# A change to a kernel

A Trainium2 kernel in raw Bass. Each change is traced through the code before it is run; then its result is given, and at the end why.

## The inputs

From the reference program:

~~~python
D_MODEL = 1024
BATCH = 1
SEQ = 1024
DEPTH = 1
DEC_BATCH = 8
DEC_SEQ = 8
PAST_LEN = 1024
PAGE_SIZE = 128
C_CONV = D_MODEL // 2
HEAD_DIM = 64
N_HEADS = D_MODEL // (2 * HEAD_DIM)
N_KV_HEADS = N_HEADS // 2
GROUP = N_HEADS // N_KV_HEADS
N_IDX_HEADS = 16
IDX_DIM = 64
TOPK_MAX = 256
Q_BLOCK = 128
CONV_WIDTH = 31
ROPE_THETA = 500000.0
ROPE_FRACTION = 4
D_MIX = C_CONV + N_HEADS * HEAD_DIM
D_FF = -(-(8 * D_MODEL) // (3 * 256)) * 256
IN_SPLIT_SIZES = (C_CONV, C_CONV, N_HEADS * HEAD_DIM, N_KV_HEADS * HEAD_DIM,
                  N_KV_HEADS * HEAD_DIM, N_IDX_HEADS * IDX_DIM, IDX_DIM)
D_IN = sum(IN_SPLIT_SIZES) + N_IDX_HEADS
kernel_name = 'hymba_conformer_dsa_decoder_step'
_drawn_inputs = setup_inputs
def setup_inputs(seed: int = 0) -> dict:
    key = jax.random.key(seed)
    ks = jax.random.split(key, 24)
    f32 = jnp.float32
    n_pages = PAST_LEN // PAGE_SIZE
    n_used = DEC_BATCH * n_pages
    n_pool = n_used + n_used // 4
    def nrm(k, shape, scale=1.0):
        return jax.random.normal(k, shape, f32) * scale
    page_table = jax.random.permutation(ks[0], n_pool)[:n_used].reshape(DEC_BATCH, n_pages).astype(jnp.int32)
    return {
        'x_prompt': nrm(ks[1], (BATCH, SEQ, D_MODEL)),
        'x_sample': nrm(ks[2], (DEC_BATCH, DEC_SEQ, D_MODEL)),
        'cache_k': nrm(ks[3], (DEPTH, n_pool, PAGE_SIZE, N_KV_HEADS, HEAD_DIM)),
        'cache_v': nrm(ks[4], (DEPTH, n_pool, PAGE_SIZE, N_KV_HEADS, HEAD_DIM)),
        'cache_idx_k': nrm(ks[5], (DEPTH, n_pool, PAGE_SIZE, IDX_DIM)),
        'state_conv': nrm(ks[6], (DEPTH, DEC_BATCH, CONV_WIDTH - 1, C_CONV), 0.5),
        'page_table': page_table,
        'attn_norm_g': 1.0 + nrm(ks[7], (DEPTH, D_MODEL), 0.1),
        'w_in': nrm(ks[8], (DEPTH, D_MODEL, D_IN), D_MODEL ** -0.5),
        'q_norm_g': 1.0 + nrm(ks[9], (DEPTH, HEAD_DIM), 0.1),
        'k_norm_g': 1.0 + nrm(ks[10], (DEPTH, HEAD_DIM), 0.1),
        'conv_dw_w': nrm(ks[11], (DEPTH, CONV_WIDTH, C_CONV), CONV_WIDTH ** -0.5),
        'conv_dw_b': nrm(ks[12], (DEPTH, C_CONV), 0.01),
        'conv_ln_g': 1.0 + nrm(ks[13], (DEPTH, C_CONV), 0.1),
        'conv_ln_b': nrm(ks[14], (DEPTH, C_CONV), 0.01),
        'w_out': nrm(ks[15], (DEPTH, D_MIX, D_MODEL), D_MIX ** -0.5),
        'ffn_norm_g': 1.0 + nrm(ks[16], (DEPTH, D_MODEL), 0.1),
        'w_gate': nrm(ks[17], (DEPTH, D_MODEL, D_FF), D_MODEL ** -0.5),
        'w_up': nrm(ks[18], (DEPTH, D_MODEL, D_FF), D_MODEL ** -0.5),
        'w_down': nrm(ks[19], (DEPTH, D_FF, D_MODEL), D_FF ** -0.5),
    }
def setup_inputs(seed=0):
    import zlib
    import numpy as np
    out = dict(_drawn_inputs(seed))
    spreads = {}
    factors = {'q_norm_g': 5.734, 'conv_dw_b': 6.399, 'conv_ln_b': 8.0}
    for name, (base, spread) in spreads.items():
        noise = np.random.default_rng([zlib.crc32(name.encode()), seed]).standard_normal(out[name].shape)
        drawn = base * np.exp(spread * noise) if base else spread * noise
        out[name] = __import__('jax').numpy.asarray(drawn.astype(out[name].dtype))
    for name, factor in factors.items():
        out[name] = (out[name] * factor).astype(out[name].dtype)
    return out
~~~

## The kernel

This version passes the check below. Parts that the changes do not touch are left out, as marked.

~~~python
from contextlib import ExitStack
import numpy as np
import concourse.bass as bass
from concourse import mybir
F32 = mybir.dt.float32
F32R = mybir.dt.float32r
BF16 = mybir.dt.bfloat16
I32 = mybir.dt.int32
ALU = mybir.AluOpType
ACT = mybir.ActivationFunctionType
AX_X = mybir.AxisListType.X
P = 128
D = 1024
S = 1024
NS, TS = 8, 8
PAST, PAGE = 1024, 128
NPG = PAST // PAGE
C = 512
NH, NKV, HD = 8, 4, 64
NI, ID = 16, 64
TOPK = 256
W = 31
F = 2816
KT = D // P
CT = C // P
SR = NS * TS
ROWS = S + SR
NT = S // P + 1
SAMPLE = NT - 1
# ... lines 30 to 35 left out
KIW = ID + NI
# ... lines 37 to 39 left out
RMS_EPS, LN_EPS = 1e-6, 1e-5
RAW, SLOTS = 2, 6
N_KIW, N_U, N_QI, N_KV, N_Q, N_OUT, N_FFN = 0, 1, 9, 17, 21, 25, 33
FG = F // P // 2
BLOCKS = [(0, 384), (384, 768), (768, ROWS)]
ALL = [SAMPLE] + list(range(S // P))
# ... lines 46 to 48 left out
NB = len(BLOCKS)
# ... lines 50 to 63 left out
def rows_of(t):
    return SR if t == SAMPLE else P
def cols_of(t):
    return slice(t * P, t * P + rows_of(t))
# ... lines 68 to 75 left out
K_ID, K_TRI, K_COS, K_SIN = 0, P, 2 * P, 2 * P + NT * 16
# ... lines 77 to 84 left out
K_LB = K_LG + CT
K_IOTA = K_LB + CT
# ... lines 87 to 93 stand in the diff
    f[:, K_ID:K_ID + P] = np.eye(P)
    after = np.arange(P)[None, :] > np.arange(P)[:, None]
    f[:, K_TRI:K_TRI + P] = np.where(after, FAR, 0.0)
    half = HD // 8
# ... lines 98 to 119 left out
def decoder_program(nc, A, O):
    ctx = ExitStack()
    with ctx:
        def sb(name, shape, dt=F32):
            return ctx.enter_context(nc.sbuf_tensor(name, shape, dt))
        def sem(name):
            return ctx.enter_context(nc.semaphore(name))
        hi_t = sb("hi_t", [P, KT, ROWS], F32R)
        lo_t = sb("lo_t", [P, KT, ROWS], F32R)
        w_base = (nc.sbuf_base + 31) // 32 * 32
        w_hi = sb("w_hi", [P, SLOTS, D], F32R)
        w_lo = sb("w_lo", [P, SLOTS, D], F32R)
        w_raw = sb("w_raw", [P, RAW, D])
        kf = sb("kf", [P, K_END])
# ... lines 134 to 140 stand in the diff
        wi_tok = sb("wi_tok", [P, NT, NI])
        wts = sb("wts", [NI, SR])
        kin_t = sb("kin_t", [P, SR])
        m8 = sb("m8", [P, 8])
        ones = sb("ones", [P, P])
# ... lines 146 to 167 left out
        def at(name, off, shape, dt=F32):
# ... lines 169 to 180 stand in the diff
        qs_tok = at_w("qs_tok", (SLOTS - 1) * D * 4, [P, NI, 2 * ID], F32R)
# ... lines 182 to 187 left out
        kiw = at("kiw", 71200, [P, NT, KIW])
# ... lines 189 to 202 left out
        PU = W - 1
        u = at("u", 29216, [P, CT, PU + S])
# ... lines 205 to 211 stand in the diff
        y = at("y", 37952, [P, CT, ROWS])
        u_a = [at("u_a2", 29856, [P, PU + S]), at("u_a3", 55360, [P, PU + S])]
# ... lines 214 to 250 left out
        ps = ctx.enter_context(nc.psum_tensor("ps", [P, 8, 512], F32))
        def wide(b, n, r=slice(0, P)):
            return ps[r, b:b + -(-n // 512), :].rearrange("p a b -> p (a b)")[:, 0:n]
# ... lines 254 to 264 stand in the diff
        split_hi = sem("split_hi")
        split_lo = sem("split_lo")
# ... lines 267 to 271 left out
        pool_step = sem("pool_step")
        kiw_mm = sem("kiw_mm")
        kiw_left = sem("kiw_left")
        kiw_ps = sem("kiw_ps")
        kiw_evac = sem("kiw_evac")
# ... lines 277 to 309 left out
        u_mm = sem("u_mm")
        glu_sig = sem("glu_sig")
        glu_mul = sem("glu_mul")
# ... lines 313 to 391 left out
        ident = kf[:, K_ID:K_ID + P]
# ... lines 393 to 404 left out
            return mcnt[:, mask_at(t):mask_at(t) + (t + 1) * P]
# ... lines 406 to 412 stand in the diff
            j = NH * i + (h // 4) * 4 + (h % 2) * 2 + h // 2 % 2
# ... lines 414 to 426 left out
        def _(sp):
# ... lines 428 to 440 left out
            def load_unit(n):
                if n >= RAW:
                    sp.wait_ge(split_lo, n - RAW + 1)
                dst = w_raw[:, n % RAW, :]
                if n < N_U:
                    dst = dst[:, 0:KT * KIW].rearrange("p (k n) -> p k n", k=KT)
                elif N_U <= n < N_QI or n >= N_OUT:
                    dst = dst.rearrange("p (k n) -> p k n", k=KT)
# ... lines 449 to 471 stand in the diff
            for ct in range(CT):
                dst = us[:, ct, :].rearrange("p (b w) -> p b w", b=NS)[:, :, 0:PU]
                sp.dma_start(dst, A["state_t"][ct * P:(ct + 1) * P]).then_inc(u_state, 16)
            for n in range(4, 17):
                load_unit(n)
            sp.wait_ge(glu_mul, 3 * CT)
            sp.wait_ge(u_state, 16 * CT)
            sp.dma_start(u_scr[:, :, :], u[:, LATE:CT, :]).then_inc(u_out, 16)
            sp.dma_start(us_scr[:, :, :], us[:, :, :]).then_inc(u_out, 16)
# ... lines 481 to 486 left out
            sp.wait_ge(consts_in, 48)
# ... lines 488 to 583 left out
            for m in range(KT):
                sp.wait_ge(y_added, NDOWN * (FG - 1) + (1 + KT * (NB - 1) + m + 1))
                sp.dma_start(O["y_t"][m * P:(m + 1) * P, a:z], x1[:, m, a:z]).then_inc(stores, 16)
            sp.wait_ge(ki_out, 32)
            sp.wait_ge(stores, 16 * (4 + NB - 1 + KT))
        @block.gpsimd
        def _(pool):
            pool.memset(half_neg[:, :], -0.5).then_inc(pool_step, 1)
            pool.memset(ones[:, :], 1.0 / C).then_inc(consts_made, 1)
            def width(n):
                return KT * KIW if n == 0 else D
            def used(n):
# ... lines 596 to 602 stand in the diff
                return (w_used, 3 * c + i + 1) if i < 3 else (proj_done, BASE[c + 2])
            def split(n):
                w = width(n)
                pool.wait_ge(raw_in[n % RAW], 16 * (n // RAW + 1))
                if n >= SLOTS:
                    pool.wait_ge(*used(n - SLOTS))
                pool.tensor_copy(w_hi[:, n % SLOTS, 0:w], w_raw[:, n % RAW, 0:w]).then_inc(split_hi, 1)
# ... lines 610 to 622 stand in the diff
                pool.tensor_tensor(hk[:, 1, 0:m], hk[:, 0, 0:m], half_neg[:, 0:m], ALU.pow)
                pool.tensor_tensor(hk[0:SR, 1, m:], hk[0:SR, 0, m:], half_neg[0:SR, 0:NKV], ALU.pow).then_inc(head_rs, 1)
            def query_inverses(o):
# ... lines 626 to 631 left out
                else:
# ... lines 633 to 643 stand in the diff
            pool.memset(w_all[:, :, :], 0.0).then_inc(consts_made, 1)
            for i in range(NSEL):
                pool.wait_ge(qs_hi, i + 1)
                pool.tensor_tensor(qs_tok[:, :, ID:], qi_tok[:, i, :].rearrange("p (h d) -> p h d", d=ID),
                                   qs_tok[:, :, 0:ID].bitcast(F32), ALU.subtract).then_inc(qs_lo, 1)
# ... lines 649 to 660 left out
            for k in range(len(BLOCKS)):
# ... lines 662 to 670 left out
                pool.tensor_tensor(lnr[:, 3 * k:3 * k + 3], lnr[:, 3 * k:3 * k + 3], half_neg[:, 0:3],
                                   ALU.pow).then_inc(lnr_ready, 1)
# ... lines 673 to 680 left out
            pool.wait_ge(lnv_ready, NB + 1)
            pool.tensor_tensor(rs1[:, :], rs1[:, :], half_neg[:, 0:NT], ALU.pow).then_inc(lnr_ready, 1)
            def scale_silu(g, m):
                a, z = BLOCKS[m % 3]
# ... lines 685 to 691 stand in the diff
                        for m in range(3 * (j // 2), 3 * (j // 2) + 3):
# ... lines 693 to 703 left out
                    pool.tensor_tensor(w_lo[:, slot, :], w_raw[:, raw, :], w_hi[:, slot, :].bitcast(F32),
                                       ALU.subtract).then_inc(split_lo, 1)
# ... lines 706 to 708 left out
        def _(pe):
            def unit(n, k, width_):
                s = slice(k * width_, (k + 1) * width_)
                return w_hi[:, n % SLOTS, s], w_lo[:, n % SLOTS, s]
            def three(out, a_hi, a_lo, b_hi, b_lo, first, last):
# ... lines 714 to 729 stand in the diff
                b = 4 if t == SAMPLE else t
# ... lines 731 to 733 left out
            def project(c, n0, width_, evac):
                tiles = CHUNKS[c]
                groups = [tiles[0:1], [t for t in tiles[1:] if t < 4], [t for t in tiles[1:] if t >= 4]]
                per = KT // 4
                for gi, group in enumerate(groups):
                    if c == 1:
                        pe.wait_ge(glu_mul, 3 * CT if gi == 2 else 3 * CT - 2)
                    for t in group:
                        before = last_in_bank(c, t)
                        if before is not None:
                            pe.wait_ge(evac, before)
                    for k in range(KT):
                        n = n0 + k // per
                        if gi == 0 and k % per == 0:
                            pe.wait_ge(split_lo, n + 1)
# ... lines 749 to 761 left out
            def new_index_keys():
                pe.wait_ge(cst_ready, 2)
                pe.transpose(ps[0:ID, 0, 0:SR], kiw[0:SR, SAMPLE, 0:ID], ident[0:SR, 0:SR])
                pe.transpose(ps[0:NI, 0, SR:2 * SR], wi_tok[0:SR, SAMPLE, :], ident[0:SR, 0:SR]).then_inc(kin_ps, 1)
            def index_keys():
                pe.wait_ge(kin_ready, 3)
                pe.matmul(ps[:, 1, 0:SR], kf[0:NI, K_E:K_E + P], wts[:, :], start=True, stop=True).then_inc(wx_done, 1)
                for t in range(S // P):
                    out = ps[half_of(t // 4), 0, (t % 4) * P:(t % 4 + 1) * P]
                    if t < 4:
                        pe.transpose(out, kiw[:, t, 0:ID], ident)
# ... lines 773 to 812 stand in the diff
                pe.transpose(ps[0:PU, 0, ct * P:(ct + 1) * P], u_last[:, ct, 0:PU], ident)
                mm = pe.transpose(ps[0:SR, 1, ct * P:(ct + 1) * P], u_last[:, ct, PU:], ident)
# ... lines 815 to 1130 left out
            def row_scales():
                for t in range(NT):
                    a = BLOCKS[t // 3][0]
                    r = rows_of(t)
                    if t % 3 == 0:
                        pe.wait_ge(lnd_ready, NB + t // 3 + 1)
# ... lines 1137 to 1140 left out
            def gate_up(g, opening, c, gu):
                n = N_FFN + 2 * c + gu
                pe.wait_ge(split_lo, g * 6 + (n + 1))
                for j, (a, z) in enumerate(BLOCKS):
# ... lines 1145 to 1153 stand in the diff
                    mm.then_inc(up_mm if gu else gate_mm, 1)
# ... lines 1155 to 1158 left out
            def ffn_group(g, opening):
                for c in range(2):
                    for gu in range(2):
# ... lines 1162 to 1168 stand in the diff
                    for m in range(KT):
# ... lines 1170 to 1180 left out
        def _(act):
            steps = [0]
            def link(ins):
# ... lines 1184 to 1228 stand in the diff
                    act.wait_ge(qit_ps, 2 * i)
                act.activation(qs_tok[:, :, 0:ID], qi_tok[:, i, :].rearrange("p (h d) -> p h d", d=ID), ACT.Copy
# ... lines 1231 to 1236 left out
            def take_index_inputs(c, o):
# ... lines 1238 to 1240 left out
                act.activation(qi_tok[0:r, t - FIRST, (c - 1) * 512:c * 512],
                               ps[0:r, 4 if t == SAMPLE else t, :], ACT.Copy).then_inc(proj_evac, 1)
# ... lines 1243 to 1285 left out
            for odd in range(2):
                for bank in range(2):
                    src = ps[0:ID, 6 + bank, :].rearrange("p (h b o t) -> p o h b t", h=8, o=2, t=TS)[:, odd]
                    dst = qis_t[half_of(odd), :, 8 * bank:8 * bank + 8, :].rearrange(
# ... lines 1290 to 1294 left out
            for odd in range(2):
                src = ps[:, (2, 5)[odd], SR:2 * SR].rearrange("p (b o t) -> p o b t", o=2, t=TS)[:, odd]
                dst = rl_new[:, :].rearrange("p (b o t) -> p o b t", o=2, t=TS)[:, odd]
# ... lines 1298 to 1304 left out
            def take_keys_values(o):
                t = CHUNKS[3][o]
                r = rows_of(t)
                src = ps[0:r, 4 if t == SAMPLE else t, :]
# ... lines 1309 to 1425 left out
            def take_sample_outputs(pr):
                act.wait_ge(sot_ps, pr + 1)
                for hh in range(4):
                    kh, odd = hh // 2, hh % 2
                    src = ps[kh * HD:(kh + 1) * HD, 7, 384:512].rearrange(
                        "p (r a h t) -> p a r h t", r=2, a=2, h=4)[:, :, :, hh, :]
                    dst = mix_s[odd * HD:(odd + 1) * HD, :, :].rearrange(
# ... lines 1433 to 1489 left out
            with act.Fori(0, FG) as g:
                for c in range(2):
# ... lines 1492 to 1495 left out
                    for m in range(3 * c, 3 * c + 3):
# ... lines 1497 to 1500 left out
                        act.activation(f_hi[:, c, a:z], ff[:, m % 2, 0:z - a], ACT.Copy).then_inc(f_hi_ready, 1)
        @block.vector
        def _(dve):
            steps = [0]
            def link(ins):
# ... lines 1506 to 1528 stand in the diff
                link(dve.tensor_tensor(t2[:, :, 8:16], x[:, :, 0:8], sin[:, :, 8:16], ALU.mult))
                return dve.tensor_tensor(x[:, :, 0:16], t1, t2, ALU.add)
            def rope_tile(x, t, heads):
                r = rows_of(t)
                cos = kf[0:r, K_COS + 16 * t:K_COS + 16 * t + 16].unsqueeze(1).broadcast_to([r, heads, 16])
                sin = kf[0:r, K_SIN + 16 * t:K_SIN + 16 * t + 16].unsqueeze(1).broadcast_to([r, heads, 16])
# ... lines 1535 to 1550 stand in the diff
                sin = kf[0:r, K_SIN + 16 * t0:K_SIN + 16 * t1].rearrange("p (t d) -> p t d", d=16)
                ta, tb = (rt[0:r, i, 0:(t1 - t0) * 16].rearrange("p (h d) -> p h d", d=16) for i in range(2))
# ... lines 1553 to 1570 left out
            def sample_taps(ct, half):
# ... lines 1572 to 1575 left out
                rows = us_a[:, ct, :].rearrange("p (b w) -> p b w", b=NS)[:, bs, 0:TS]
# ... lines 1577 to 1580 left out
                dve.tensor_reduce(ys[:, bs, :], tap_p[:, :, :, :], AX_X, ALU.add).then_inc(stap_done, 1)
                if half == 1:
                    dve.wait_ge(stap_done, 3 * ct + 2)
                    dve.tensor_scalar(ys, ys, kf[:, K_CB + ct:K_CB + ct + 1], None, ALU.add).then_inc(stap_done, 1)
            def index_key_lows():
# ... lines 1586 to 1592 left out
                dve.wait_ge(consts_made, 2)
                for b in range(NS):
                    s = slice(b * TS, (b + 1) * TS)
                    ins = dve.tensor_tensor(w_all[:, b, s], ps[:, 1, s], kf[:, K_M + b * TS:K_M + (b + 1) * TS], ALU.mult)
# ... lines 1597 to 1615 stand in the diff
                conv_taps(U_TAPS[ct], U_TAPS[ct + 1])
# ... lines 1617 to 1632 left out
            for i in range(NSEL):
# ... lines 1634 to 1636 left out
                for h in range(NI):
# ... lines 1638 to 1640 left out
                    src = rl3[n % 3]
# ... lines 1642 to 1665 left out
            def largest_left(k, part):
# ... lines 1667 to 1670 left out
                if part == 0:
                    link(dve.tensor_scalar(place, work, s_hi[0:r, k:k + 1], None, ALU.is_gt, ALU.add,
                                           accum_out=s_cnt[0:r, k:k + 1]))
# ... lines 1674 to 1678 left out
            def halve(cols, here, there, base, counted):
# ... lines 1680 to 1690 left out
                for i in range(HALVINGS):
# ... lines 1692 to 1696 left out
                    for k in here:
                        work, place, r = select_tile(k)
                        ins = dve.tensor_scalar(count_place(k), work, s_mid[0:r, k:k + 1], None, ALU.is_lt, ALU.add,
                                                accum_out=s_cnt[0:r, k:k + 1])
# ... lines 1701 to 1911 left out
            def sample_queries():
                link(dve.memset(q_blk[:, :, :, :], 0.0))
                dve.wait_ge(qt_ready, QUERY_ORDER.index(SAMPLE) + 1)
                for h in range(NH):
                    part, hh = divmod(h, 4)
                    kh, j = hh // 2, 2 * part + h % 2
                    half = slice(kh * HD, (kh + 1) * HD)
# ... lines 1919 to 1964 left out
            dve.tensor_tensor(lo_t[:, CT:KT, cols_of(SAMPLE)], mix_s[:, :, :],
                              hi_t[:, CT:KT, cols_of(SAMPLE)].bitcast(F32), ALU.subtract).then_inc(mixs_lo, 1)
# ... lines 1967 to 1970 left out
            def add_ssq(s):
# ... lines 1972 to 1977 left out
                else:
                    dve.tensor_tensor(ssq[:, a:z], ssq[:, a:z], sq1[:, s % 2, 0:z - a], ALU.add).then_inc(ssq_added, 1)
# ... lines 1980 to 1986 stand in the diff
            dve.sem_inc(f_ready, 1)
            dve.sem_inc(gate_taken, 1)
            dve.sem_inc(y_added, 1)
            for s in range(NDOWN):
# ... lines 1991 to 1997 stand in the diff
                    add_ssq(s - 1)
# ... lines 1999 to 2002 left out
            dve.wait_ge(var_mm, NB + 1)
            dve.tensor_scalar(rs1[0:SR, SAMPLE:NT], ps[0:SR, 4, SAMPLE:NT], C / D, RMS_EPS, ALU.mult, ALU.add)
            dve.tensor_scalar(rs1[:, 0:SAMPLE], ps[:, 4, 0:SAMPLE], C / D, RMS_EPS, ALU.mult, ALU.add).then_inc(lnv_ready, 1)
            dve.wait_ge(lnr_ready, NB + 1)
            for k in range(NB):
                if k > 0:
                    dve.wait_ge(lnb_mm, NB + k)
                for t in range(3 * k, 3 * k + 3):
                    r = rows_of(t)
# ... lines 2012 to 2018 stand in the diff
                    dve.wait_ge(gate_mm, g * 6 + (m + 1))
# ... lines 2020 to 2064 left out
def kernel(**inputs):
# ... lines 2066 to 2073 left out
    def by_channel(x):
        return x.reshape(-1, CT, P).transpose(2, 1, 0).reshape(P, -1)
# ... lines 2076 to 2095 stand in the diff
    arrays = {k: np.ascontiguousarray(v) for k, v in arrays.items()}
    nc = bacc.Bacc("TRN2", target_bir_lowering=False, num_devices=1)
    A = {k: nc.dram_tensor(f"in_{k}", v.shape, mybir.dt.from_np(v.dtype), kind="ExternalInput").ap()
# ... lines 2099 to 2104 left out
~~~

## The check

Each version is built for the chip and then run in the instruction-level simulator with its race detector on. The run must end, and the outputs must be finite and agree with the reference within bounds. A version can fail by a data race, a semaphore race, a deadlock, NaN or inf, wrong values, a read of memory that it has not written, or a refusal by the build. The simulator fills memory that was never written with NaN and refuses most reads of bytes that still belong to an earlier tile. The race detector takes semaphore waits and drains, with what follows from them, as order. Queue order serves between TensorE's matmuls and transposes, except in the row-tile case below; on another engine it does not order a compute instruction's write after an earlier compute instruction's read, whatever the distance. It also counts as data races, when nothing orders them, two engines on one PSUM bank and 32-partition quadrant, reads included; two matmuls from different row tiles of one tiling mode into one bank and quadrant; and two Pool instructions in which different Q7 cores both read or both write the same 16 partitions, the cores being counted from each operand's start partition. A wait on an engine's compute instruction covers its earlier compute instructions. Most reads of SBUF or PSUM bytes last written under another tensor's name are refused, padding included.

## Change 1, to the kernel above

~~~diff
--- before.py
+++ after.py
@@ -87,7 +87,8 @@
 K_FEW = K_IOTA + 8
 K_GQC = K_FEW + NSEL + 1
 K_GF = K_GQC + 1
-K_END = K_GF + KT
+K_GA = K_GF + KT
+K_END = K_GA + KT
 ROT = 16
 def shape_constants():
     f = np.zeros((P, K_END), np.float32)
@@ -134,7 +135,6 @@
         kb = sb("kb", [P, P + NS * SR + SR], BF16)
         ident_r = sb("ident_r", [P, P], F32R)
         half_neg = sb("half_neg", [P, 4 * NT])
-        ms = sb("ms", [P, NT])
         rs = sb("rs", [P, NT])
         rs1 = sb("rs1", [P, NT])
         rt = sb("rt", [P, 2, SAMPLE * 16])
@@ -169,12 +169,11 @@
             return nc.alloc_sbuf_tensor_at(name, shape, dt, offset=arena + off)
         def at_w(name, off, shape, dt=F32):
             return nc.alloc_sbuf_tensor_at(name, shape, dt, offset=w_base + off)
-        xin = at("xin", 0, [P, 3, D])
-        xn = at("xn", 12288, [P, 2, D])
-        sq = at("sq", 20480, [P, D])
-        gbc = at("gbc", 24576, [P, D])
+        xt = at("xt", 0, [P, KT, ROWS])
+        sq = [at("sq0", 34816, [P, KT // 2, 384]), at("sq1h", 55296, [P, KT // 2, 384])]
+        diag = at("diag", 61440, [P, 3, P])
         qi_tok = at("qi_tok", 0, [P, NSEL + 1, D])
-        kiw_t = at("kiw_t", 20480, [KIW, ROWS])
+        kiw_t = at("kiw_t", 50944, [KIW, ROWS])
         qs_t = [at("qs_t0", 28672, [P, NI, P], F32R), at_w("qs_t1", 4096, [P, NI, P], F32R)]
         ki_hh = at_w("ki_hh", 0, [P, S], F32R)
         ki_ll = at_w("ki_ll", (2 * SLOTS - 1) * D * 4, [P, S], F32R)
@@ -205,7 +204,7 @@
         us = at("us", 46080, [P, CT, NS * (PU + TS)])
         y_e = at("y_e", 50944, [P, EARLY, S])
         cst = at("cst", 64000, [SR, 2, C])
-        sig = at("sig", 20512, [P, 2, 384])
+        sig = at("sig", 64000, [P, 2, 384])
         u_last = at("u_last", 68352, [P, CT, PU + SR])
         us_a = at("us_a", 21024, [P, CT, NS * (PU + TS)])
         tap_p = at("tap_p", 25888, [P, NS // 2, TS, W])
@@ -254,11 +253,13 @@
         consts_in = sem("consts_in")
         consts_made = sem("consts_made")
         x_in = [sem(f"x_in{i}") for i in range(3)]
-        g_in = sem("g_in")
+        sq_ready = sem("sq_ready")
+        sums_mm = sem("sums_mm")
         ms_ready = sem("ms_ready")
+        diag_ready = sem("diag_ready")
+        rsbc_mm = sem("rsbc_mm")
         rs_ready = sem("rs_ready")
         xn_ready = sem("xn_ready")
-        xt_done = sem("xt_done")
         hi_ready = sem("hi_ready")
         lo_ready = sem("lo_ready")
         raw_in = [sem(f"raw_in{i}") for i in range(RAW)]
@@ -406,7 +407,9 @@
         def half_of(b):
             return slice(b % 2 * ID, (b % 2 + 1) * ID)
         def u_bank(s):
-            return (s + 2) % 8
+            return (3, 5, 6, 4, 7, 0, 1, 2)[s % 8]
+        def halves(j):
+            return [(slice(4 * h, 4 * h + 4), slice(*BLOCKS[j])) for h in range(2)]
         def index_bank(i, part):
             return 2 * part if i == 0 else 6
         def head_scale(i, h):
@@ -449,23 +452,17 @@
                 else:
                     dst = dst.rearrange("p (k n) -> p k n", k=2)
                 sp.dma_start(dst, unit_source(n)).then_inc(raw_in[n % RAW], 16)
-            def load_x(o):
-                t = ALL[o]
-                if o >= 3:
-                    sp.wait_ge(xn_ready, o - 2)
-                src = A["x_sample"] if t == SAMPLE else A["x_prompt"][cols_of(t), :]
-                sp.dma_start(xin[0:rows_of(t), o % 3, :], src).then_inc(x_in[o % 3], 16)
+            def load_x(j):
+                a, z = BLOCKS[j]
+                sp.dma_start(xt[:, :, a:z], A["x_t"].rearrange("(k p) r -> p k r", p=P)[:, :, a:z]).then_inc(x_in[j], 16)
             load_x(0)
-            sp.dma_start(gbc[:, :], A["attn_norm_g"].broadcast_to([P, D])).then_inc(g_in, 16)
+            sp.dma_start(kf[:, :], A["kf"]).then_inc(consts_in, 16)
+            load_unit(0)
             load_x(1)
+            load_unit(1)
             load_x(2)
-            sp.dma_start(kf[:, :], A["kf"]).then_inc(consts_in, 16)
             sp.dma_start(pages[:, :], A["page_table"]).then_inc(consts_in, 16)
             sp.dma_start(kb[:, :], A["kb"]).then_inc(consts_in, 16)
-            load_unit(0)
-            load_unit(1)
-            for o in range(3, NT):
-                load_x(o)
             sp.dma_start(O["conv_sample"][:, 0:PU - TS, :], A["state"][:, TS:PU, :]).then_inc(cst_out, 16)
             for n in range(2, 4):
                 load_unit(n)
@@ -596,7 +593,7 @@
                 if n == 0:
                     return kiw_mm, len(BLOCKS)
                 if N_U <= n < N_QI:
-                    return u_mm, 3 * (n - N_U + 1)
+                    return u_mm, (n - N_U) // 2 * 6 + 5 + (n - N_U) % 2
                 if n >= N_OUT:
                     return out_mm, OUT_ORDER.index((n - N_OUT, NB - 1)) + 1
                 c, i = divmod(n - N_QI, 4)
@@ -610,13 +607,10 @@
                 pool.wait_ge(split_hi, n + 1)
                 pool.tensor_tensor(w_lo[:, n % SLOTS, 0:w], w_raw[:, n % RAW, 0:w],
                                    w_hi[:, n % SLOTS, 0:w].bitcast(F32), ALU.subtract).then_inc(split_lo, 1)
-            def row_rs(q, r, width_):
-                pool.wait_ge(ms_ready, q + 1)
-                pool.tensor_scalar(rs[0:r, q:q + 1], ms[0:r, q:q + 1], 1.0 / width_, RMS_EPS,
-                                   ALU.mult, ALU.add).then_inc(pool_step, 1)
-                pool.wait_ge(pool_step, q + 2)
-                pool.tensor_tensor(rs[0:r, q:q + 1], rs[0:r, q:q + 1], half_neg[0:r, 0:1],
-                                   ALU.pow).then_inc(rs_ready, 1)
+            def row_rs(j):
+                pool.wait_ge(ms_ready, j + 1)
+                pool.tensor_tensor(rs[:, 3 * j:3 * j + 3], rs[:, 3 * j:3 * j + 3], half_neg[:, 0:3], ALU.pow
+                                   ).then_inc(rs_ready, 1)
             def key_inverses():
                 pool.wait_ge(head_ms, 1)
                 m = SAMPLE * NKV
@@ -633,11 +627,10 @@
                     power.then_inc(head_pow, 1)
                     pool.wait_ge(head_pow, o)
                     pool.tensor_scalar(x, x, -1.0, None, ALU.mult).then_inc(head_rs, 1)
-            for o in range(NT):
-                row_rs(o, rows_of(ALL[o]), D)
-                if o in (2, 5):
-                    split(o // 3)
-            for n in range(2, 17):
+            for j in range(NB):
+                row_rs(j)
+                split(j)
+            for n in range(NB, 17):
                 split(n)
             pool.wait_ge(kit_ps, 1)
             pool.wait_ge(ki_out, 32)
@@ -685,7 +678,7 @@
                 pool.wait_ge(silu_f, g * 6 + (m + 1))
                 pool.tensor_tensor(sg[:, m % 3, 0:z - a], sg[:, m % 3, 0:z - a], rs_all[:, a:z], ALU.mult
                                    ).then_inc(sg_ready, 1)
-            pool.wait_ge(rs_ready, NT + NB)
+            pool.wait_ge(rs_ready, 2 * NB)
             with pool.Fori(0, FG - 1) as g:
                 for j in range(6):
                     if j in (0, 2):
@@ -714,16 +707,6 @@
                 pe.matmul(out, a_hi, b_hi, start=first, stop=False)
                 pe.matmul(out, a_hi, b_lo, start=False, stop=False)
                 return pe.matmul(out, a_lo, b_hi, start=False, stop=last)
-            def transpose_rows(q, src, r):
-                pe.wait_ge(xn_ready, q + 1)
-                if q >= 4:
-                    pe.wait_ge(hi_ready, q - 3)
-                    pe.wait_ge(lo_ready, q - 3)
-                for k in range(KT):
-                    b = 2 * (q % 4) + k // 4
-                    mm = pe.transpose(ps[:, b, (k % 4) * P:(k % 4) * P + r], src[:, k * P:(k + 1) * P],
-                                      ident[0:r, 0:r])
-                mm.then_inc(xt_done, 1)
             def last_in_bank(c, t):
                 if t == 4:
                     return BASE[c] + 1
@@ -773,40 +756,76 @@
                     else:
                         mm = pe.matmul(out, kiw[:, t, 0:ID], ident, start=True, stop=True)
                 mm.then_inc(kit_ps, 1)
-            pe.wait_ge(consts_in, 48)
-            for o in range(NT):
-                transpose_rows(o, xn[0:rows_of(ALL[o]), o % 2, :], rows_of(ALL[o]))
-            pe.wait_ge(hi_ready, NT)
-            pe.wait_ge(lo_ready, NT)
-            pe.wait_ge(split_lo, 1)
-            for j, (a, z) in enumerate(BLOCKS):
+            def rows_sums(j):
+                for h in range(2):
+                    pe.wait_ge(sq_ready, 2 * j + h + 1)
+                    for t in range(3 * j, 3 * j + 3):
+                        r = rows_of(t)
+                        for k in range(KT // 2):
+                            mm = pe.matmul(ps[0:r, 4, 2 * t + h:2 * t + h + 1],
+                                           sq[h][:, k, t % 3 * P:t % 3 * P + r], ones[:, 0:1],
+                                           start=(k == 0), stop=(k == KT // 2 - 1))
+                    mm.then_inc(sums_mm, 1)
+            def spread_scales(j):
+                pe.wait_ge(diag_ready, j + 1)
+                for t in range(3 * j, 3 * j + 3):
+                    r = rows_of(t)
+                    mm = pe.matmul(ps[:, 5 + j, t % 3 * P:t % 3 * P + r], ones[0:r, :], diag[0:r, t % 3, 0:r],
+                                   start=True, stop=True)
+                mm.then_inc(rsbc_mm, 1)
+            def key_block(j):
+                a, z = BLOCKS[j]
+                if j == 0:
+                    pe.wait_ge(split_lo, N_KIW + 1)
                 for k in range(KT):
+                    if k % 4 == 0:
+                        pe.wait_ge(lo_ready, 2 * j + k // 4 + 1)
                     mm = three(ps[0:KIW, j, 0:z - a], *unit(N_KIW, k, KIW), hi_t[:, k, a:z], lo_t[:, k, a:z],
                                k == 0, k == KT - 1)
-                mm.then_inc(kiw_mm, 1)
+                    if (j, k) == (0, 3):
+                        rows_sums(1)
+                        spread_scales(1)
+                    if (j, k) == (0, 7):
+                        mm.then_inc(kiw_mm, 1)
+                if j > 0:
+                    mm.then_inc(kiw_mm, 1)
+            def gated_block(s):
+                ct, j, g = s // 6, s % 6 // 2, s % 2
+                n = N_U + 2 * ct + g
+                a, z = BLOCKS[j]
+                if j == 0:
+                    pe.wait_ge(split_lo, n + 1)
+                if s == 6:
+                    pe.wait_ge(kiw_evac, 1)
+                if s >= 8:
+                    before = s - 8
+                    pe.wait_ge(glu_sig if before % 2 else glu_mul, 3 * (before // 6) + before % 6 // 2 + 1)
+                for k in range(KT):
+                    mm = three(ps[:, u_bank(s), 0:z - a], *unit(n, k, P), hi_t[:, k, a:z], lo_t[:, k, a:z],
+                               k == 0, k == KT - 1)
+                mm.then_inc(u_mm, 1)
+            pe.wait_ge(consts_made, 1)
+            pe.wait_ge(pool_step, 1)
+            rows_sums(0)
+            spread_scales(0)
+            key_block(0)
+            rows_sums(2)
+            gated_block(0)
+            spread_scales(2)
+            gated_block(1)
+            key_block(1)
+            gated_block(2)
+            gated_block(3)
+            key_block(2)
+            gated_block(4)
             pe.wait_ge(kiw_left, len(BLOCKS))
             for t in range(NT):
                 r = rows_of(t)
-                mm = pe.transpose(ps[0:r, t // 6, t % 6 * KIW:t % 6 * KIW + KIW], kiw_t[:, cols_of(t)],
+                mm = pe.transpose(ps[0:r, 1 + t // 6, t % 6 * KIW:t % 6 * KIW + KIW], kiw_t[:, cols_of(t)],
                                   ident[0:KIW, 0:KIW])
             mm.then_inc(kiw_ps, 1)
-            for ct in range(CT):
-                for g in range(2):
-                    n = N_U + 2 * ct + g
-                    pe.wait_ge(split_lo, n + 1)
-                    for j, (a, z) in enumerate(BLOCKS):
-                        s = (2 * ct + g) * 3 + j
-                        if s == 6:
-                            pe.wait_ge(kiw_evac, 1)
-                        if s >= 8:
-                            before = s - 8
-                            c2, g2, j2 = before // 6, before // 3 % 2, before % 3
-                            pe.wait_ge(glu_sig if g2 else glu_mul, 3 * c2 + j2 + 1)
-                        for k in range(KT):
-                            w = unit(n, k, P)
-                            mm = three(ps[:, u_bank(s), 0:z - a], *w, hi_t[:, k, a:z], lo_t[:, k, a:z],
-                                       k == 0, k == KT - 1)
-                        mm.then_inc(u_mm, 1)
+            for s in range(5, 6 * CT):
+                gated_block(s)
             project(1, N_QI, 512, proj_evac)
             pe.wait_ge(ulast_ready, CT)
             for ct in range(CT):
@@ -1145,9 +1164,9 @@
                     done = 3 * c + j
                     pe.wait_ge(f_ready if gu else gate_taken, g * 6 + (1 + max(0, done - 2)))
                     if opening and 2 * c + gu == 0:
-                        pe.wait_ge(lo_ready, NT + KT * (j + 1))
+                        pe.wait_ge(lo_ready, 2 * NB + KT * (j + 1))
                     if opening and (c, gu, j) == (0, 1, 2):
-                        pe.wait_ge(rs_ready, NT + NB)
+                        pe.wait_ge(rs_ready, 2 * NB)
                     for k in range(KT):
                         mm = three(ps[:, 3 * gu + j, 0:z - a], *unit(n, k, P), hi_t[:, k, a:z], lo_t[:, k, a:z],
                                    k == 0, k == KT - 1)
@@ -1162,7 +1181,7 @@
                         gate_up(g, opening, c, gu)
                 pe.wait_ge(split_lo, g * 6 + (N_FFN + 6))
                 if opening:
-                    pe.wait_ge(rs_ready, NT + NB)
+                    pe.wait_ge(rs_ready, 2 * NB)
                 for j, (a, z) in enumerate(BLOCKS):
                     pe.wait_ge(f_hi_ready, g * 6 + (4 + j))
                     pe.wait_ge(f_lo_ready, g * 6 + (4 + j))
@@ -1184,45 +1203,49 @@
                 steps[0] += 1
                 ins.then_inc(act_step, 1)
                 act.wait_ge(act_step, steps[0])
-            def square_rows(q, src, junk, r):
-                if q > 0:
-                    act.wait_ge(ms_ready, q)
-                act.activation(junk[0:r, :], src, ACT.Square, accum_out=ms[0:r, q:q + 1]).then_inc(ms_ready, 1)
-            def take_hi(q):
-                t = ALL[q]
-                r = rows_of(t)
-                act.wait_ge(xt_done, q + 1)
-                for half in range(2):
-                    b = 2 * (q % 4) + half
-                    ins = act.activation(hi_t[:, 4 * half:4 * half + 4, cols_of(t)],
-                                         ps[:, b, :].rearrange("p (k c) -> p k c", k=4)[:, :, 0:r], ACT.Copy)
-                ins.then_inc(hi_ready, 1)
-            for o in range(NT + 1):
-                if o < NT:
-                    t = ALL[o]
-                    act.wait_ge(x_in[o % 3], 16 * (o // 3 + 1))
-                    square_rows(o, xin[0:rows_of(t), o % 3, :], sq, rows_of(t))
-                if o > 0:
-                    take_hi(o - 1)
-            act.wait_ge(lo_ready, NT)
-            for j, (a, z) in enumerate(BLOCKS):
+            def square_rows(j):
+                act.wait_ge(x_in[j], 16)
+                for h, (ks, rows) in enumerate(halves(j)):
+                    if j > 0:
+                        act.wait_ge(sums_mm, 2 * (j - 1) + h + 1)
+                    act.activation(sq[h][:, :, 0:rows.stop - rows.start], xt[:, ks, rows], ACT.Square).then_inc(sq_ready, 1)
+            def take_hi(j):
+                for h, (ks, rows) in enumerate(halves(j)):
+                    act.wait_ge(xn_ready, 2 * j + h + 1)
+                    act.activation(hi_t[:, ks, rows], xt[:, ks, rows], ACT.Copy).then_inc(hi_ready, 1)
+            def take_keys(j):
+                a, z = BLOCKS[j]
                 act.wait_ge(kiw_mm, j + 1)
                 act.activation(kiw_t[:, a:z], ps[0:KIW, j, 0:z - a], ACT.Copy).then_inc(kiw_left, 1)
+            def take_gate(n):
+                ct, j = divmod(n, 3)
+                a, z = BLOCKS[j]
+                s = 2 * n + 1
+                act.wait_ge(u_mm, s + 1)
+                if n >= 2:
+                    act.wait_ge(glu_mul, n - 1)
+                act.activation(sig[:, n % 2, 0:z - a], ps[:, u_bank(s), 0:z - a], ACT.Sigmoid).then_inc(glu_sig, 1)
+            square_rows(0)
+            square_rows(1)
+            take_hi(0)
+            square_rows(2)
+            take_hi(1)
+            take_keys(0)
+            take_gate(0)
+            take_hi(2)
+            take_keys(1)
+            take_gate(1)
+            take_keys(2)
             act.wait_ge(kiw_ps, 1)
-            act.activation(kiw[:, 0:6, :], ps[:, 0, 0:6 * KIW].rearrange("p (t n) -> p t n", t=6), ACT.Copy)
-            act.activation(kiw[:, 6:SAMPLE, :], ps[:, 1, 0:2 * KIW].rearrange("p (t n) -> p t n", t=2), ACT.Copy)
-            act.activation(kiw[0:SR, SAMPLE, :], ps[0:SR, 1, 2 * KIW:3 * KIW], ACT.Copy).then_inc(kiw_evac, 1)
+            act.activation(kiw[:, 0:6, :], ps[:, 1, 0:6 * KIW].rearrange("p (t n) -> p t n", t=6), ACT.Copy)
+            act.activation(kiw[:, 6:SAMPLE, :], ps[:, 2, 0:2 * KIW].rearrange("p (t n) -> p t n", t=2), ACT.Copy)
+            act.activation(kiw[0:SR, SAMPLE, :], ps[0:SR, 2, 2 * KIW:3 * KIW], ACT.Copy).then_inc(kiw_evac, 1)
+            take_gate(2)
             act.wait_ge(kiw_ready, 1)
             act.dma_start(O["ki_prompt"].rearrange("(t p) d -> p t d", p=P), kiw[:, 0:SAMPLE, 0:ID]).then_inc(ki_out, 16)
             act.dma_start(O["ki_sample"], kiw[0:SR, SAMPLE, 0:ID]).then_inc(ki_out, 16)
-            for ct in range(CT):
-                for j, (a, z) in enumerate(BLOCKS):
-                    n = 3 * ct + j
-                    s = (2 * ct + 1) * 3 + j
-                    act.wait_ge(u_mm, s + 1)
-                    if n >= 2:
-                        act.wait_ge(glu_mul, n - 1)
-                    act.activation(sig[:, n % 2, 0:z - a], ps[:, u_bank(s), 0:z - a], ACT.Sigmoid).then_inc(glu_sig, 1)
+            for n in range(3, 3 * CT):
+                take_gate(n)
             def split_index_queries(i):
                 act.wait_ge(qi_ready, BASE[2] + i + 2)
                 if i > 0:
@@ -1506,23 +1529,38 @@
                 steps[0] += 1
                 ins.then_inc(dve_step, 1)
                 dve.wait_ge(dve_step, steps[0])
-            def norm_rows(q, src, dst, g_tile, r, places):
-                dve.wait_ge(rs_ready, q + 1)
-                if q >= places:
-                    dve.wait_ge(xt_done, q - places + 1)
-                dve.scalar_tensor_tensor(dst, src, rs[0:r, q:q + 1], g_tile[0:r, :], ALU.mult, ALU.mult
-                                         ).then_inc(xn_ready, 1)
-            def take_lo(q):
-                t = ALL[q]
-                r = rows_of(t)
-                dve.wait_ge(hi_ready, q + 1)
-                for half in range(2):
-                    b = 2 * (q % 4) + half
-                    ks = slice(4 * half, 4 * half + 4)
-                    ins = dve.tensor_tensor(lo_t[:, ks, cols_of(t)],
-                                            ps[:, b, :].rearrange("p (k c) -> p k c", k=4)[:, :, 0:r],
-                                            hi_t[:, ks, cols_of(t)].bitcast(F32), ALU.subtract)
-                ins.then_inc(lo_ready, 1)
+            def row_means(j):
+                dve.wait_ge(sums_mm, 2 * j + 2)
+                c = slice(3 * j, 3 * j + 3)
+                two = ps[:, 4, 0:2 * NT].rearrange("p (t h) -> p t h", h=2)
+                if j == 2:
+                    dve.tensor_reduce(rs[0:SR, SAMPLE:NT], two[0:SR, SAMPLE:NT, :], AX_X, ALU.add)
+                    c = slice(3 * j, SAMPLE)
+                link(dve.tensor_reduce(rs[:, c], two[:, c, :], AX_X, ALU.add))
+                c = slice(3 * j, 3 * j + 3)
+                dve.tensor_scalar(rs[:, c], rs[:, c], C / D, RMS_EPS, ALU.mult, ALU.add).then_inc(ms_ready, 1)
+            def row_diagonals(j):
+                dve.wait_ge(rs_ready, j + 1)
+                if j > 0:
+                    dve.wait_ge(rsbc_mm, j)
+                for t in range(3 * j, 3 * j + 3):
+                    r = rows_of(t)
+                    ins = dve.tensor_scalar(diag[0:r, t % 3, 0:r], ident[0:r, 0:r], rs[0:r, t:t + 1], float(C),
+                                            ALU.mult, ALU.mult)
+                ins.then_inc(diag_ready, 1)
+            def norm_rows(j):
+                a, z = BLOCKS[j]
+                dve.wait_ge(rsbc_mm, j + 1)
+                for k in range(KT):
+                    ins = dve.scalar_tensor_tensor(xt[:, k, a:z], xt[:, k, a:z], kf[:, K_GA + k:K_GA + k + 1],
+                                                   ps[:, 5 + j, 0:z - a], ALU.mult, ALU.mult)
+                    if k % 4 == 3:
+                        ins.then_inc(xn_ready, 1)
+            def take_lo(j, h):
+                ks, rows = halves(j)[h]
+                dve.wait_ge(hi_ready, 2 * j + h + 1)
+                dve.tensor_tensor(lo_t[:, ks, rows], xt[:, ks, rows], hi_t[:, ks, rows].bitcast(F32), ALU.subtract
+                                  ).then_inc(lo_ready, 1)
             def rope(x, cos, sin, t1, t2):
                 dve.tensor_tensor(t1, x[:, :, 0:16], cos, ALU.mult)
                 dve.tensor_tensor(t2[:, :, 0:8], x[:, :, 8:16], sin[:, :, 0:8], ALU.mult)
@@ -1535,16 +1573,42 @@
                 t1, t2 = (rt[0:r, i, 0:heads * 16].rearrange("p (h d) -> p h d", h=heads) for i in range(2))
                 return rope(x, cos, sin, t1, t2)
             dve.memset(lnr[:, :], 1.0)
+            dve.memset(rs[:, :], 1.0)
+            link(dve.memset(rt[:, :, :], 0.0))
+            dve.wait_ge(consts_in, 16 * 3)
+            row_means(0)
+            row_diagonals(0)
+            norm_rows(0)
+            row_means(1)
+            take_lo(0, 0)
+            row_diagonals(1)
+            take_lo(0, 1)
+            norm_rows(1)
+            row_means(2)
+            take_lo(1, 0)
+            row_diagonals(2)
+            take_lo(1, 1)
+            norm_rows(2)
+            take_lo(2, 0)
+            take_lo(2, 1)
             dve.memset(u[:, :, 0:PU], 0.0)
-            link(dve.memset(rt[:, :, :], 0.0))
-            dve.wait_ge(g_in, 16)
-            for o in range(NT + 1):
-                if o < NT:
-                    r = rows_of(ALL[o])
-                    norm_rows(o, xin[0:r, o % 3, :], xn[0:r, o % 2, :], gbc, r, 2)
-                if o > 0:
-                    take_lo(o - 1)
-            dve.wait_ge(consts_in, 48)
+            def gate_values(n):
+                ct, j = divmod(n, 3)
+                a, z = BLOCKS[j]
+                new = us[:, ct, :].rearrange("p (b w) -> p b w", b=NS)[:, :, PU:]
+                b = u_bank(2 * n)
+                dve.wait_ge(glu_sig, n + 1)
+                if z <= S:
+                    ins = dve.tensor_tensor(u[:, ct, PU + a:PU + z], ps[:, b, 0:z - a], sig[:, n % 2, 0:z - a],
+                                            ALU.mult)
+                else:
+                    dve.tensor_tensor(u[:, ct, PU + a:PU + S], ps[:, b, 0:S - a], sig[:, n % 2, 0:S - a],
+                                      ALU.mult)
+                    ins = dve.tensor_tensor(new, ps[:, b, S - a:z - a].rearrange("p (b t) -> p b t", b=NS),
+                                            sig[:, n % 2, S - a:z - a].rearrange("p (b t) -> p b t", b=NS), ALU.mult)
+                ins.then_inc(glu_mul, 1)
+            gate_values(0)
+            gate_values(1)
             dve.wait_ge(kiw_evac, 1)
             for t0, t1, r in ((0, SAMPLE, P), (SAMPLE, NT, SR)):
                 cos = kf[0:r, K_COS + 16 * t0:K_COS + 16 * t1].rearrange("p (t d) -> p t d", d=16)
@@ -1597,19 +1661,8 @@
                 ins.then_inc(wall_ready, 1)
             for ct in range(CT):
                 new = us[:, ct, :].rearrange("p (b w) -> p b w", b=NS)[:, :, PU:]
-                for j, (a, z) in enumerate(BLOCKS):
-                    n = 3 * ct + j
-                    b = u_bank(2 * ct * 3 + j)
-                    dve.wait_ge(glu_sig, n + 1)
-                    if z <= S:
-                        ins = dve.tensor_tensor(u[:, ct, PU + a:PU + z], ps[:, b, 0:z - a], sig[:, n % 2, 0:z - a],
-                                                ALU.mult)
-                    else:
-                        dve.tensor_tensor(u[:, ct, PU + a:PU + S], ps[:, b, 0:S - a], sig[:, n % 2, 0:S - a],
-                                          ALU.mult)
-                        ins = dve.tensor_tensor(new, ps[:, b, S - a:z - a].rearrange("p (b t) -> p b t", b=NS),
-                                                sig[:, n % 2, S - a:z - a].rearrange("p (b t) -> p b t", b=NS), ALU.mult)
-                    ins.then_inc(glu_mul, 1)
+                for n in range(max(2, 3 * ct), 3 * ct + 3):
+                    gate_values(n)
                 dve.wait_ge(glu_mul, 3 * ct + 3)
                 dve.tensor_copy(u_last[:, ct, 0:PU], u[:, ct, S:S + PU])
                 dve.tensor_copy(u_last[:, ct, PU:].rearrange("p (b t) -> p b t", b=NS), new).then_inc(ulast_ready, 1)
@@ -1980,7 +2033,7 @@
             def split_rows(j):
                 a, z = BLOCKS[j]
                 for k in range(KT):
-                    dve.wait_ge(hi_ready, NT + KT * j + k + 1)
+                    dve.wait_ge(hi_ready, 2 * NB + KT * j + k + 1)
                     dve.scalar_tensor_tensor(lo_t[:, k, a:z], x1[:, k, a:z], kf[:, K_GF + k:K_GF + k + 1],
                                              hi_t[:, k, a:z].bitcast(F32), ALU.mult, ALU.subtract).then_inc(lo_ready, 1)
             dve.memset(rs1[:, :], 1.0)
@@ -1991,7 +2044,7 @@
                 m, j = OUT_ORDER[s]
                 a, z = BLOCKS[j]
                 if m % 4 == 0:
-                    dve.wait_ge(x_in[m // 4], 16 * (3 + 4))
+                    dve.wait_ge(x_in[m // 4], 16 * (1 + 4))
                 dve.wait_ge(out_mm, s + 1)
                 dve.tensor_tensor(x1[:, m, a:z], x1[:, m, a:z], ps[:, s % 8, 0:z - a], ALU.add).then_inc(x1_added, 1)
                 if s > 0:
@@ -2012,7 +2065,7 @@
                     ins = dve.tensor_scalar(diag1[0:r, t % 3, 0:r], ident[0:r, 0:r], rs1[0:r, t:t + 1], float(C),
                                             ALU.mult, ALU.mult)
                 ins.then_inc(lnd_ready, 1)
-            dve.wait_ge(rs_ready, NT + NB)
+            dve.wait_ge(rs_ready, 2 * NB)
             with dve.Fori(0, FG) as g:
                 def scale_gate(m):
                     a, z = BLOCKS[m % 3]
@@ -2076,20 +2129,19 @@
     spread(a["q_norm_g"][0], K_GQ, f)
     f[:, K_GQC] = np.tile(np.concatenate([np.ones(ROT, np.float32), a["q_norm_g"][0][ROT:]]), 2)
     spread(a["k_norm_g"][0], K_GK, f)
-    f[:, K_GF:K_END] = a["ffn_norm_g"][0].reshape(KT, P).T
+    f[:, K_GF:K_GA] = a["ffn_norm_g"][0].reshape(KT, P).T
+    f[:, K_GA:K_END] = a["attn_norm_g"][0].reshape(KT, P).T
     f[:, K_CW:K_CB] = by_channel(a["conv_dw_w"][0])
     f[:, K_CB:K_LG] = by_channel(a["conv_dw_b"][0])
     f[:, K_LG:K_LB] = by_channel(a["conv_ln_g"][0])
     f[:, K_LB:K_IOTA] = by_channel(a["conv_ln_b"][0])
     arrays = {
-        "x_prompt": a["x_prompt"][0], "x_sample": a["x_sample"].reshape(SR, D),
         "x_t": np.concatenate([a["x_prompt"][0].T, a["x_sample"].reshape(SR, D).T], 1),
         "cache_kt": a["cache_k"][0].reshape(pool, PAGE, NKV * HD).transpose(0, 2, 1),
         "cache_v": a["cache_v"][0].reshape(pool, PAGE, NKV * HD),
         "cache_it": a["cache_idx_k"][0].transpose(0, 2, 1),
         "state_t": a["state_conv"][0].transpose(2, 0, 1), "state": a["state_conv"][0],
         "page_table": a["page_table"].reshape(1, -1),
-        "attn_norm_g": a["attn_norm_g"],
         "w_in": a["w_in"][0], "w_out": a["w_out"][0], "w_gate": a["w_gate"][0], "w_up": a["w_up"][0],
         "w_down": a["w_down"][0], "kf": f, "kb": b.astype(ml_dtypes.bfloat16),
     }
~~~

### Trace

1. The diff in order.
- Constants: `K_GA` adds KT columns to `kf` (32 bytes per partition); `ms` (36 bytes) goes.
- Arena: `xt` at 0, `sq[0]` at 34816, `sq[1]` at 55296, `diag` at 61440, `kiw_t` at 50944, `sig` at 64000.
- Semaphores: `sq_ready`, `sums_mm`, `diag_ready`, `rsbc_mm` come; `g_in`, `xt_done` go.
- `u_bank` is now a table; `halves(j)` is new.
- SP: three block loads of `x_t`, constants and units 0 and 1 interleaved.
- Pool: `used` for U units, `row_rs(j)`, three splits between the scales, waits moved from `NT + NB` to `2 * NB`.
- PE: `rows_sums`, `spread_scales`, `key_block`, `gated_block` in a new order; kiw transposes go to banks 1 and 2.
- PE FFN: `lo_ready` and `rs_ready` counts rebased.
- ACT: squares, `take_hi`, `take_keys`, `take_gate` interleaved.
- DVE: `row_means`, `row_diagonals`, `norm_rows`, `take_lo`, `gate_values`, then rebased counts.
- Host: `x_t` is the one source of x, and `attn_norm_g` goes into `kf`.

2. Arena bytes. `xt` is 8·1088·4 = 34816, so 0 to 34816. `sq[0]` is 4·384·4 = 6144, to 40960; `sq[1]` ends at 61440; `diag` ends at 61440 + 1536 = 62976; `kiw_t` is 50944 to 55296; `sig` is 64000 to 67072. These are disjoint. `u` is 29216 to 46080 and overlaps `xt` and `sq[0]`; this is taken up in step 7.

3. First consumers. `rows_sums` reads `ones`, written by Pool's memset that raises `consts_made`; PE has `pe.wait_ge(consts_made, 1)`. `square_rows(0)` waits `x_in[0]` at 16, which `load_x(0)` gives. DVE reads `ident` and `kf` after `dve.wait_ge(consts_in, 16 * 3)`, and three loads raise it by 48. The fp32 matmul with `ones[:, 0:1]` writes one fp32 column of bank 4 from SBUF operands, a legal place. The memset of `rs` to 1.0 gives partitions 64 to 127 of column 8 a value, and the following `link` on `rt` covers it. These close.

4. Block 0 by hand. ACT: `square_rows(0)` raises `sq_ready` to 2. PE: `rows_sums(0)` waits 1 then 2, and raises `sums_mm` to 2. DVE: `row_means(0)` waits `2 * 0 + 2` = 2, then `ms_ready` = 1. Bank 4 is read by DVE only after PE's sums, and PE next touches bank 5. Pool: `row_rs(0)` waits `ms_ready` 1, `rs_ready` = 1. DVE: `row_diagonals(0)`, `diag_ready` = 1. PE: `spread_scales(0)` writes bank 5, `rsbc_mm` = 1. DVE: `norm_rows(0)` waits 1 and raises `xn_ready` to 2. In the meantime ACT runs `square_rows(1)`: after `x_in[1]` its waits are `sums_mm` 1 and 2, both met, so `sq_ready` reaches 4. ACT then runs `take_hi(0)`, and `hi_ready` reaches 2. Every step so far can be taken.

5. Next on each queue.
- PE calls `key_block(0)`. It waits `split_lo` at `N_KIW + 1` = 1, which Pool's `split(0)` gives after `row_rs(0)`. At k = 0, `k % 4 == 0` holds, so `pe.wait_ge(lo_ready, 2 * j + k // 4 + 1)` asks for `lo_ready` ≥ 1.
- DVE, after `norm_rows(0)`, calls `row_means(1)`, and only then `take_lo(0, 0)`. `row_means(1)` opens with `dve.wait_ge(sums_mm, 2 * j + 2)`, which is 4.

Who raises `sums_mm` to 3 and 4? Only `rows_sums(1)`, whose single call stands in `key_block(0)` under `if (j, k) == (0, 3)`. PE reaches it after the k = 0 wait. Who raises `lo_ready` to 1? In the prologue only `take_lo`, whose first call is behind `row_means(1)` on DVE. The other `lo_ready` increments printed, in `split_rows`, come far later on DVE.

6. Could something break that circle? The new semaphore `sums_mm` is at 2 from `rows_sums(0)`, two increments of one each. Engine instructions of one queue do not pass a blocked wait: the Trainium skill's PSUM page has the ScalarE, VectorE and GpSimdE queues as strict FIFO, and PE's reorder window only pulls weight loads ahead of matmuls, in its TensorE page's account. So `rows_sums(1)` does not come before PE's wait, nor `take_lo(0, 0)` before DVE's. ACT continues to `square_rows(2)`, where it waits `sums_mm` at `2 * 1 + 0 + 1` = 3, and stops too. Pool finishes `split(0)` and stops in `row_rs(1)` at `ms_ready` 2. SP can go on only until raw slots are exhausted. PE waits on DVE, DVE waits on PE: a cycle on every schedule.

7. Remaining places, as if the circle were absent. `take_lo(2, 1)` reads `xt[:, 4:8, 768:1088]`; for k = 6 these are bytes 26112 + 3072 = 29184 to 30464. The next DVE instruction `dve.memset(u[:, :, 0:PU], 0.0)` writes 29216 to 29336 for ct 0. No wait stands between them, and queue order does not order this write after the read on VectorE. `gate_values(0)` writes from 29336 as well and waits `glu_sig` 1, which rests on `u_mm` 2, `kiw_mm` 1 and `xn_ready` 4, none of them implying `take_lo(2, 1)` finished. That is a data race, but it lies behind the cycle.

8. Gate order. `gated_block(s)` takes `ct, j, g`; s = 0 is value block 0 in bank 3 and s = 1 the gate in bank 5. Bank 5 held the `spread_scales(0)` output read by `norm_rows(0)`. `key_block(0)` at k = 4 waits `lo_ready` 2, from DVE after `norm_rows(0)`, so bank 5 is closed. s = 2 uses bank 6, whose reader `norm_rows(1)` precedes the `take_lo(1, ·)` that `key_block(1)` awaits. s = 4 uses bank 7 after `key_block(2)`, covered likewise. s = 3 uses bank 4: its last reader `row_means(2)` comes before `take_lo(1, 0)` on DVE, so it closes too.

9. Counts. Unit n's last block in `used`: for ct = 0, g = 0 the last s is 4, count 5; for g = 1 it is s = 5, count 6; the formula gives 5 and 6. `rs_ready` ends at 3 from the prologue, plus NB, which is `2 * NB`. `lo_ready` and `hi_ready` both end the prologue at 6 = `2 * NB`. `x_in` had three loads each and now has one, so `16 * (1 + 4)` agrees with the former `16 * (3 + 4)`. All close.

10. Weighing. The cycle of step 5 is met first and is certain: `lo_ready` stays 0, `sums_mm` stays 2, and the instructions on either side of the later `u` and `xt` race cannot be reached. No build refusal shows in the new operands, and `kf` and `ms` nearly cancel in space. The forecast is that the run never ends, with PE at `lo_ready` ≥ 1 and DVE at `sums_mm` ≥ 4.

Verdict before the run: it deadlocks (chance of passing: 2 in 100).

### Result

The version deadlocked.

~~~text
DeadlockException: Deadlock detected!
simulate(): machine quiescent with 67 timeline(s) still parked — deadlock:
  core 0 I-146: parked on SemWait { wait: SyncWait { sync_type: semaphore, id: 117, ant_name: Some("split_lo"), wait_mode: sem_ge_imm, wait_value: Some(2), wait_reg: None }, receive_overhead_ns: 0 }
  core 0 I-2236: parked on SemWait { wait: SyncWait { sync_type: semaphore, id: 107, ant_name: Some("ms_ready"), wait_mode: sem_ge_imm, wait_value: Some(2), wait_reg: None }, receive_overhead_ns: 35 }
  core 0 I-2641: parked on SemWait { wait: SyncWait { sync_type: semaphore, id: 113, ant_name: Some("lo_ready"), wait_mode: sem_ge_imm, wait_value: Some(1), wait_reg: None }, receive_overhead_ns: 29 }
[cut]
~~~

## Trying a fix

Step 5 found this: `lo_ready` 1 in the message is PE's wait, `ms_ready` 2 is Pool's. With `rows_sums(1)` left inside `key_block(0)`, `take_lo(0, 0)` must precede `row_means(1)`. Step 7's `xt` race needs a wait. The new `u_bank` also puts s = 23 in bank 2, which `project` likely reuses at `3 * CT - 2`.

~~~diff
--- before.py
+++ after.py
@@ -721,5 +721,5 @@
                 for gi, group in enumerate(groups):
                     if c == 1:
-                        pe.wait_ge(glu_mul, 3 * CT if gi == 2 else 3 * CT - 2)
+                        pe.wait_ge(glu_mul, 3 * CT if gi > 0 else 3 * CT - 2)
                     for t in group:
                         before = last_in_bank(c, t)
@@ -1580,6 +1580,6 @@
             row_diagonals(0)
             norm_rows(0)
+            take_lo(0, 0)
             row_means(1)
-            take_lo(0, 0)
             row_diagonals(1)
             take_lo(0, 1)
@@ -1592,4 +1592,5 @@
             take_lo(2, 0)
             take_lo(2, 1)
+            dve.wait_ge(lo_ready, 2 * NB)
             dve.memset(u[:, :, 0:PU], 0.0)
             def gate_values(n):
~~~

`take_lo(0, 0)` needs only `hi_ready` 1, so PE reaches `rows_sums(1)`; `row_diagonals(1)` still precedes `take_lo(0, 1)`, so `spread_scales(1)` closes too. `lo_ready` 6 orders every reader of `xt` before the `u` writes. `glu_mul` 12 covers the sigmoid of s = 23; the last three `gate_values` run back to back, so no new circle shows. The risk is a clash of the moved `sig`, `kiw_t` or banks with left-out lines. Chance of passing: 82 in 100.

The patched version passed the check.

The run confirms that the three hunks together pass; a chip did not run them. No hunk was tested alone, so the bank 2 wait is not proven: it rests on `CHUNKS`, which is left out. The swap cures the cycle and keeps the change's interleaving. The patch gives up a possible overlap of the second tile group of `project(1, ...)` with `gate_values(10)` and `gate_values(11)`.

## Why change 1 failed

The code decides the cycle: each wait's only raiser sat behind the other wait. Before the change, PE issued every `transpose_rows` call before its key matmuls, so no statistic of a later block stood behind a `lo_ready` wait for an earlier one's matmuls.

A chip would hang too: the Trainium skill's PSUM page keeps VectorE in strict FIFO, and its TensorE page lets PE pull only LDWEIGHTS forward.

For `u`, a write needs order after earlier reads of its bytes, and VectorE queue order does not give it. The old input buffers ended at 28672, below `u` at 29216.

For bank 2, PE may write only after the gate's reader. The old `(s + 2) % 8` put s = 16 there, which `glu_mul` ≥ 10 covers; the new table puts s = 23 there.

The trace in hindsight. The forecast was right. Step 5 decided it, and step 6 ruled out an escape.

The race of step 7 (`take_lo(2, 1)` reading `xt` bytes 29184 to 30464 against the memset of 29216 to 29336) lay behind the cycle and never showed in a message. The patched version orders it with a `lo_ready` wait, which was not run alone.

The trace missed another likely fault: `take_gate(11)` reads bank 2, while `project(1, ...)` waited only `glu_mul` ≥ 10 before its second group of tiles. The old wait was not run without the cycle. The patched version waits for 12 there.

To carry over. When phases of several engines are interleaved by hand, find the instruction that raises each wait to its count and check that no wait in front of it, directly or through other engines, needs something that stands behind the first wait. Here the call nested inside `key_block` had to be traced against the DVE call order. When a bank table is permuted, recheck the waits of the next phase that reuses those banks.
